# A change to a kernel

A Trainium2 kernel in raw Bass. Each change is traced through the code before it is run; then its result is given, and at the end why.

## The inputs

From the reference program:

~~~python
D_MODEL = 1024
BATCH = 1
SEQ = 512
DEPTH = 1
D_MIX = D_MODEL
D_A = D_MIX // 2
D_B = D_MIX - D_A
CHUNK = 128
H_A = 4
HD_A = D_A // H_A
H_B = 4
HD_B = D_B // H_B
CONV_W = 31
D_FF = 4 * D_MODEL
IN_COLS = 2 * D_A + 2 * D_B
EPS = 1e-6
HEAD_DIM = 64
DSA_HEADS = 8
DIFF_HEADS = 4
DIFF_DIM = 64
IDX_HEADS = 8
IDX_DIM = 64
TOPK_MAX = 256
D_FF_2 = 4 * D_MODEL
ROPE_THETA = 10000.0
Q_BLOCK = 128
NEG = -1e30
DSA_W = DSA_HEADS * HEAD_DIM
DIFF_W = DIFF_HEADS * 2 * DIFF_DIM
MIX_W = DSA_W + DIFF_W
IN_SIZES = (DSA_W, DSA_W, DSA_W,
            IDX_HEADS * IDX_DIM, IDX_DIM, IDX_HEADS,
            DIFF_W, DIFF_W, DIFF_W)
IN_COLS_2 = int(sum(IN_SIZES))
SPLIT_POINTS = tuple(int(v) for v in np.cumsum(IN_SIZES)[:-1])
f32 = jnp.float32
_drawn_inputs = setup_inputs
def setup_inputs(seed=0):
    out = dict(first_inputs(seed))
    for name, value in second_inputs(seed + 1).items():
        if name != "x":
            out[name + "_2"] = value
    return out
def setup_inputs(seed=0):
    import zlib
    import numpy as np
    out = dict(_drawn_inputs(seed))
    spreads = {}
    factors = {'sgu_ln_g': 9.54,
     'sgu_ln_b': 23.607,
     'conv_ln_b': 3.391,
     'g_post_mix_2': 3.989,
     'g_pre_mlp_2': 12.617,
     'g_post_mlp_2': 45.136,
     'g_diff_sub_2': 12.129,
     'lambda_q1_2': 43.528,
     'lambda_k1_2': 200.0,
     'lambda_q2_2': 2.781,
     'sgu_b': 3.059}
    for name, (base, spread) in spreads.items():
        noise = np.random.default_rng([zlib.crc32(name.encode()), seed]).standard_normal(out[name].shape)
        drawn = base * np.exp(spread * noise) if base else spread * noise
        out[name] = __import__('jax').numpy.asarray(drawn.astype(out[name].dtype))
    for name, factor in factors.items():
        out[name] = (out[name] * factor).astype(out[name].dtype)
    return out
~~~

## The kernel

This version passes the check below. Parts that the changes do not touch are left out, as marked.

~~~python
from contextlib import ExitStack
import math
import numpy as np
import concourse.bass as bass
from concourse import mybir
F32 = mybir.dt.float32
F32R = mybir.dt.float32r
ALU = mybir.AluOpType
ACT = mybir.ActivationFunctionType
P = 128
D = 1024
S = 512
KT = D // P
TB = S // P
FF = 4 * D
FT = FF // P
FH = FT // 2
# ... lines 18 to 25 left out
DIFF_HEADS = 4
# ... lines 27 to 31 left out
ATT_SCALE = 64 ** -0.5
SLOTS = 4
WARM_MIDDLE = 2
Q = S // 2
EARLY = slice(0, Q)
LATE = slice(Q, S)
# ... lines 38 to 42 left out
C_FF1 = C_OUT1 + 8
C_IDXK = C_FF1 + 4 * FH
# ... lines 45 to 49 left out
C_QK = C_VA + 4
C_OUT2 = C_QK + 8
C_FF2 = C_OUT2 + 8
CHUNKS = C_FF2 + 4 * FH
E_V, E_U, E_OUT1 = 8, 12, 16
E_FF1 = E_OUT1 + 16
E_P2 = E_FF1 + 2 * FH
E_VD = E_P2 + 13
E_VA = E_VD + 4
E_QK = E_VA + 4
E_OUT2 = E_QK + 8
E_FF2 = E_OUT2 + 16
TURNED_NORMS = (0, 5, 9)
DIFF_TILES = DIFF_HEADS * TB
# ... lines 64 to 72 stand in the diff
OUT2_BANKS = (0, 6, 2, 3)
X1_BANKS = (4, 5, 6, 3)
QK_BANKS = (0, 1, 2, 0, 1, 2, 0, 2)
QK_EVICTED = (0, 0, 0, 1, 2, 3, 4, 6)
MOVES_AFTER = {C_QK + 10: 6, C_QK + 12: 7, C_QK + 13: 8, C_QK + 15: 9}
def part_at(n):
# ... lines 79 to 88 left out
def tile_of(n):
    if n < DIFF_TILES:
        return True, n // TB, n % TB
    return False, (n - DIFF_TILES) // TB, n % TB
LATER = slice(P, S)
def rope_tokens(g):
    return LATER if g < 2 else slice(0, S)
def score_columns(n):
    tb = n % TB
    return slice(P, 3 * P) if tb == 1 else slice(0, (tb + 1) * P)
def turns_to(n):
    return n + 1 if n < DIFF_TILES else DIFF_TILES + 2 * (n - DIFF_TILES + 1)
def turns_of(n):
    return range(1 if n < DIFF_TILES else 2)
# ... lines 103 to 111 left out
NROWS = S + 4 * HD
PAIR_RUNS = ((C_FF1 + PLAIN, PLAIN, FH // 2 - PLAIN // 2), (C_FF1 + 2 * FH, FH, FH // 2),
             (C_FF2 + PLAIN, 2 * FH + PLAIN, FH // 2 - PLAIN // 2),
             (C_FF2 + 2 * FH, 3 * FH, FH // 2))
# ... lines 116 to 130 left out
def evacuations(f):
    return E_FF1 + f if f < 2 * FH else E_FF2 + f - 2 * FH
def square_bank(p):
    return 3 if p in (pairs_of(2)[-1], pairs_of(3)[-1]) else 5
def build(nc, a):
    ctx = ExitStack()
    with ctx:
# ... lines 138 to 146 left out
        def sem(name):
            return ctx.enter_context(nc.semaphore(name))
# ... lines 149 to 159 left out
        uh = sb("uh", [P, FH, S], F32R)
        ul_at = place[0]
        ul = sb("ul", [P, FH, S], F32R)
# ... lines 163 to 194 left out
        sums0 = sb("sums0", [P, DIFF_TILES])
        scaled_eps = sb("scaled_eps", [P, DIFF_TILES])
# ... lines 197 to 199 left out
        half = FH // 2 * S * 4
# ... lines 201 to 207 left out
        rows = at("rows", [P, NROWS], F32, behind)
# ... lines 209 to 245 left out
        kept = [tmb[0], tmb[1], rb, vd[:, 2]]
        head_squares, head_means, head_roots, head_factors = (
            at(name, [P, DIFF_TILES], F32, behind + 16384 + 64 * i)
            for i, name in enumerate(("head_squares", "head_means", "head_roots", "head_factors")))
# ... lines 250 to 300 left out
        tables_scaled, rope_step, rope_ready = sem("tables_scaled"), sem("rope_step"), sem("rope_ready")
        rope_moved = [sem("rope_moved_even"), sem("rope_moved_odd")]
        ki_ready, ki_moved, wi_transposed, wnat_ready = (
            sem("ki_ready"), sem("ki_moved"), sem("wi_transposed"), sem("wnat_ready"))
        logit_done, relu_out, score_step, top_step = (
            sem("logit_done"), sem("relu_out"), sem("score_step"), sem("top_step"))
        scores_done, shifted, exp_done, probs_ready, turned, pT_ready, pv_done, o_kept = (
# ... lines 308 to 315 stand in the diff
        post_loaded, x4_turned, x4_moved, rows_done, last_added = (
            sem("post_loaded"), sem("x4_turned"), sem("x4_moved"), sem("rows_done"),
            sem("last_added"))
        x4_saved = [sem(f"x4_saved{i}") for i in range(4)]
        first_squares, first_bias, first_gained, last_squares, last_root, last_factor, last_gained, first_scaled = (
            sem("first_squares"), sem("first_bias"), sem("first_gained"), sem("last_squares"), sem("last_root"),
            sem("last_factor"), sem("last_gained"), sem("first_scaled"))
# ... lines 323 to 344 left out
        def _(sp):
# ... lines 346 to 372 left out
            moving = (C_OUT2 - 1) // SLOTS
# ... lines 374 to 385 left out
            load_range(SLOTS, C_FF1 + PLAIN + SLOTS)
            load_behind_pairs(0)
            load_range(C_FF1 + FH + SLOTS, C_FF1 + 2 * FH + SLOTS)
            load_behind_pairs(1)
            load_range(C_FF1 + 3 * FH + SLOTS, moving * SLOTS)
# ... lines 391 to 395 left out
            load_range((moving + 3) * SLOTS, C_FF2 + PLAIN + SLOTS)
            load_behind_pairs(2)
            load_range(C_FF2 + FH + SLOTS, C_FF2 + 2 * FH + SLOTS)
            load_behind_pairs(3)
            load_range(C_FF2 + 3 * FH + SLOTS, CHUNKS)
            def store(t, d):
                ds = slice(512 * d, 512 * d + 512)
# ... lines 403 to 413 left out
        def _(pool):
# ... lines 415 to 429 left out
            def high(c):
                nc.gpsimd.tensor_scalar(wh[c][:], raw[c][:], 1.0, 1.0, ALU.mult, ALU.mult).then_inc(high_ready, 1)
# ... lines 432 to 435 left out
            for i in range(4):
                quarter = slice(256 * i, 256 * i + 256)
                if i < 2:
                    nc.gpsimd.tensor_scalar(wh[0][:, quarter], raw[0][:, quarter], 1.0, 1.0, ALU.mult, ALU.mult
# ... lines 440 to 447 left out
            nc.gpsimd.tensor_scalar(wh[1][:, 512:], raw[1][:, 512:], 1.0, 1.0, ALU.mult, ALU.mult).then_inc(high_ready, 1)
# ... lines 449 to 460 left out
            def split_rounds(first, last):
                with pool.Fori(first, last) as i:
                    for c in range(SLOTS):
                        pool.wait_ge(raw_loaded[c], i * 16 + 16)
                        pool.wait_ge(chunk_done, i * SLOTS + (c - SLOTS + 1))
                        pool.sem_inc(slot_open, 1)
                        high(c)
                        pool.wait_ge(high_ready, i * SLOTS + (c + 1))
                        low(c)
            def split_chunk(n):
                pool.wait_ge(raw_loaded[n % SLOTS], 16 * (n // SLOTS + 1))
                pool.wait_ge(chunk_done, n - SLOTS + 1)
# ... lines 473 to 478 stand in the diff
                nc.gpsimd.tensor_tensor(gpad[:, j, PAD:], gpad[:, j, PAD:], tmb[j][:], ALU.mult).then_inc(glu_ready, 1)
            def head_low(h):
                pool.wait_ge(mixb_high, h + 1)
                nc.gpsimd.tensor_tensor(ul[:, 4 + h], tmb[2 + h % 2][:], uh[:, 4 + h].bitcast(F32), ALU.subtract
                                        ).then_inc(mixb_low, 1)
            pool_taps = [0]
# ... lines 485 to 520 left out
            for n in range(SLOTS, C_FF1):
                split_chunk(n)
                for job in after_chunk.get(n, ()):
                    job()
            def split_pair(p):
# ... lines 526 to 534 left out
                nc.gpsimd.tensor_scalar(high_a[:], a[:], 1.0, 1.0, ALU.mult, ALU.mult).then_inc(high_ready, 1)
# ... lines 536 to 541 left out
                nc.gpsimd.tensor_scalar(high_b[:, 0:512], b[:, 512:], 1.0, 1.0, ALU.mult, ALU.mult
# ... lines 543 to 546 left out
            def split_pairs(run):
# ... lines 548 to 550 left out
                for c in range(SLOTS):
                    n = n0 + c
                    pool.wait_ge(raw_loaded[n % SLOTS], 16 * (n // SLOTS + 1))
                    if c < 3:
                        pool.wait_ge(product_done, 6 * p + 2 * c + 2)
                    else:
                        pool.wait_ge(chunk_done, n0)
                        pool.wait_ge(ul_ready, f0)
# ... lines 559 to 569 stand in the diff
                if n == C_FF2 + 3:
                    x4_squares()
            for n in range(second_round * SLOTS + SLOTS, C_FF2 + PLAIN):
                split_chunk(n)
            split_pairs(2)
            for n in range(C_FF2 + FH + SLOTS, C_FF2 + 2 * FH):
                split_chunk(n)
            split_pairs(3)
            for n in range(C_FF2 + 3 * FH + SLOTS, CHUNKS):
                split_chunk(n)
# ... lines 580 to 584 left out
        def _(pe):
# ... lines 586 to 593 left out
            def chunk_transposed(s, out, mh, ml, operand=None, tiles0=0, start=True, stop=True, hooks={},
                                 tokens=slice(0, S)):
                for k in range(8):
                    if operand is not None:
                        pe.wait_ge(operand[0], operand[1] + k + 1)
                    ks = slice(k * P, k * P + P)
# ... lines 600 to 604 left out
            def group_natural(n0, b0, before, between=()):
                for j in range(4):
                    s = (n0 + j) % SLOTS
                    pe.wait_ge(split_ready, n0 + j + 1)
                    for t in range(TB):
                        out = bank[(b0 + t) % 4][:]
                        ts = slice(t * P, t * P + P)
                        if j == 0:
                            pe.wait_ge(evacuated, before + t + 1)
                        for kk in range(2):
                            k = 2 * j + kk
                            ws = slice(kk * 512, kk * 512 + 512)
                            high, low = wh[s][:, ws], wl[s][:, ws]
                            mm(out, xh[:, k, ts], high, start=k == 0, stop=False)
                            mm(out, xh[:, k, ts], low, start=False, stop=False)
                            last = mm(out, xl[:, k, ts], high, start=False, stop=k == 7)
# ... lines 621 to 639 left out
            def several(n0, banks, tiles0, between=None, evacuated_before=None, lag=0, begun=0):
                for turn in range(8 + lag * (len(banks) - 1)):
                    for c, b in enumerate(banks):
# ... lines 643 to 646 left out
                        ks = slice(k * P, k * P + P)
# ... lines 648 to 669 left out
            def norm_sums(i, src, which, ready, count, src2=None):
# ... lines 671 to 675 left out
                        last = nc.tensor.transpose(NB[:, t * P:t * P + P], src[:, t * P:t * P + P], ident[:])
                    else:
                        last = mm(NB[:, t:t + 1], src[:, t * P:t * P + P], inv[:, which:which + 1],
                                  start=True, stop=True)
                if src2 is not None:
                    for t in range(TB):
                        last = mm(NB[:, 4 + t:5 + t], src2[:, t * P:t * P + P], inv[:, which:which + 1],
# ... lines 683 to 689 stand in the diff
                    pe.wait_ge(o_kept, DIFF_HEADS)
                else:
                    pe.wait_ge(xl_ready, 3 * KT + 1 + 2 * (h - 2))
                for t in range(TB):
                    ts = slice(t * P, t * P + P)
                    last = nc.tensor.transpose(head_bank[h][:, ts], kept[h][:, ts], ident[:])
                last.then_inc(head_turned, 1)
            def norm_sums_last(i, count):
                pe.wait_ge(bc_used, i)
                pe.wait_ge(xl_ready, 3 * KT + DIFF_HEADS)
                mean = inv[:, 0:1].to_broadcast([P, P])
# ... lines 701 to 709 left out
            def spread(out, r):
                for t in range(TB):
                    last = nc.tensor.transpose(out[:, t * P:t * P + P], r[:, t:t + 1].to_broadcast([P, P]), ident[:])
# ... lines 713 to 741 left out
            def first_chunk():
                for k in range(KT):
                    ks = slice(k * P, k * P + P)
# ... lines 745 to 754 left out
            def chunk_highs_first(c, between=None):
# ... lines 756 to 759 left out
                for k in range(KT):
                    ks = slice(k * P, k * P + P)
# ... lines 762 to 795 left out
            def out1_highs(o, ks):
# ... lines 797 to 803 left out
                for k in ks:
                    pe.wait_ge(mixa_high, k + 1)
                    ws = slice(k * 256 + o % 2 * P, k * 256 + o % 2 * P + P)
                    mm(bank[o % 4][:], wh[n % SLOTS][:, ws], uh[:, k], start=k == 0, stop=False)
                    mm(bank[o % 4][:], wl[n % SLOTS][:, ws], uh[:, k], start=False, stop=False)
            def out1_lows(o):
                n = C_OUT1 + o // 2
                for k in range(4):
                    pe.wait_ge(mixa_low, k + 1)
                    ws = slice(k * 256 + o % 2 * P, k * 256 + o % 2 * P + P)
                    last = mm(bank[o % 4][:], wh[n % SLOTS][:, ws], ul[:, k], start=False, stop=k == 3)
                last.then_inc(chunk_done if o % 2 else first_even_done, 1)
            def out1_heads(o, ks):
                for k in ks:
# ... lines 818 to 823 left out
                    ws = slice(i * P, i * P + P)
# ... lines 825 to 830 left out
            def out1_last(o):
# ... lines 832 to 839 left out
                ws = slice(o * P, o * P + P)
# ... lines 841 to 869 left out
            def feed_first(c0, e0, xl0, i, squares, between=None):
                together = 3
                if c0 == C_FF2:
                    high_halves(c0, range(together), xl0, e0 - 4)
                several(c0, range(together), xl0, between, evacuated_before=e0 - 4, begun=c0 == C_FF2)
# ... lines 875 to 880 left out
            def product(out, slot, part, mh, ml):
                for k in range(4):
                    ks = slice(512 * part + k * P, 512 * part + k * P + P)
# ... lines 884 to 942 left out
            def feed_forward(h, c0):
# ... lines 944 to 946 left out
                dn0 = c0 + 2 * FH * h + FH
                for c in range(4):
# ... lines 949 to 952 left out
                    chunk_transposed((dn0 + c) % SLOTS, bank[4 + o][:], uh, ul, tiles0=8 * kk,
                                     operand=(ul_ready, h * FH + 8 * kk) if o == 0 else None,
# ... lines 955 to 963 left out
            feed_first(C_FF1, E_FF1, KT, 5, 2 * KT, lambda turn: out1_last(4 + turn) if turn < 4 else None)
            feed_forward(0, C_FF1)
            feed_forward(1, C_FF1)
            def project(n, u, operand=None, hooks={}, tokens=slice(0, S)):
# ... lines 968 to 974 left out
            def logits(i0):
                for i in range(i0, i0 + 4):
# ... lines 977 to 988 left out
                    r = slice(64 * (h % 2), 64 * (h % 2) + 64)
# ... lines 990 to 1012 left out
            def scores(n):
# ... lines 1014 to 1020 left out
                if n in (DIFF_TILES, DIFF_TILES + 2 * TB):
                    for half_moved in rope_moved:
                        pe.wait_ge(half_moved, 16 * 8 * (4 if n == DIFF_TILES else 5))
                q, k = (qd, kd) if diff else (qa, ka)
                for m in (n, n + 1) if tb == 0 else (n,):
                    tb = m % TB
                    for e in range(2):
                        if n and m == n:
                            pe.wait_ge(shifted, 2 * n + e - 1)
                        r = slice(64 * e, 64 * e + 64)
                        mm(bank[4 + e][:, score_columns(m)], q[r, h, tb * P:tb * P + P], k[r, h, 0:(tb + 1) * P],
                           start=True, stop=True).then_inc(scores_done, 1)
            def turn(n):
                diff, h, tb = tile_of(n)
                for e in turns_of(n):
                    pe.wait_ge(probs_ready, turns_to(n - 1) + e + 1)
                    if n == DIFF_TILES and e == 1:
# ... lines 1038 to 1045 left out
            def values(n):
                diff, h, tb = tile_of(n)
                t = slice(tb * P, tb * P + P)
# ... lines 1049 to 1063 left out
                for j in range(tb + 1):
                    b = slice(j * P, j * P + P)
# ... lines 1066 to 1073 left out
            def out2_part(o, k, slot, out):
                pe.wait_ge(xl_ready, 3 * KT + (k + 4) % 8 + 1)
                ws = slice(k % 4 * 256 + o % 2 * P, k % 4 * 256 + o % 2 * P + P)
                return three(out[:], wh[slot][:, ws], wl[slot][:, ws], xh[:, k], xl[:, k], k % 4 == 0, k % 4 == 3)
            def out2_piece(piece):
                o, k = divmod(piece, 4)
                n = C_OUT2 + o // 2
# ... lines 1081 to 1092 left out
            def project_part(c, k0, k1):
# ... lines 1094 to 1097 left out
                for k in range(k0, k1):
                    ks = slice(k * P, k * P + P)
# ... lines 1100 to 1117 left out
            def out2(m, ks):
                n = C_OUT2 + 4 + m
# ... lines 1120 to 1141 left out
            def rows_group(n0, h, d):
# ... lines 1143 to 1145 left out
                for j in range(tail):
# ... lines 1147 to 1149 left out
                    if j == 0 and d == 1:
                        pe.wait_ge(evacuated, E_FF2 + (h + 1) * FH)
                    for t in order:
                        ts = slice(t * P, t * P + P)
# ... lines 1154 to 1161 left out
                        for kk in range(2):
                            f = 2 * j + kk
                            ws = slice(kk * 512, kk * 512 + 512)
                            if d == 0 and t == order[0]:
                                pe.wait_ge(ul_ready, 2 * FH + h * FH + f + 1)
                            high, low = wh[s][:, ws], wl[s][:, ws]
                            mm(out, uh[:, f, ts], high, start=f == 0, stop=False)
                            mm(out, uh[:, f, ts], low, start=False, stop=False)
                            last = mm(out, ul[:, f, ts], high, start=False, stop=f == 15)
# ... lines 1171 to 1173 left out
                for t in range(TB):
                    ts = slice(t * P, t * P + P)
                    for j in range(tail, 8):
                        s = (n0 + j) % SLOTS
                        pe.wait_ge(split_ready, n0 + j + 1)
                        for kk in range(2):
                            f = 2 * j + kk
                            ws = slice(kk * 512, kk * 512 + 512)
                            high, low = wh[s][:, ws], wl[s][:, ws]
                            mm(bank[t][:], uh[:, f, ts], high, start=False, stop=False)
                            mm(bank[t][:], uh[:, f, ts], low, start=False, stop=False)
                            last = mm(bank[t][:], ul[:, f, ts], high, start=False, stop=f == 15)
                    if tail < 8:
                        last.then_inc(rows_done, 1)
            for h in range(2):
                if h == 0:
                    feed_first(C_FF2, E_FF2, 4 * KT, 9, 6 * KT)
                for p in pairs_of(2 + h):
                    pair(p)
                for d in range(2):
                    rows_group(C_FF2 + 2 * FH * h + FH + 8 * d, h, d)
        @block.scalar
        def _(act):
# ... lines 1197 to 1201 left out
            def norm_sd(i):
                if i in TURNED_NORMS:
                    act.wait_ge(totals_ready, TURNED_NORMS.index(i) + 1)
                    A(sd[:, 0:TB], totals[:], ACT.Sqrt, scale=1.0 / D, bias=eps[:, 0:1]).then_inc(sd_ready, 1)
# ... lines 1206 to 1212 left out
            def norm_rb(i, out):
                act.wait_ge(bc_done, i + 1)
                A(out[:], NB[:], ACT.Copy).then_inc(bc_used, 1)
            squares = [0]
            def square(src, scale=1.0):
# ... lines 1218 to 1220 left out
                A(sq[i % 2][:], src, ACT.Square, scale=scale).then_inc(sq_ready, 1)
# ... lines 1222 to 1224 left out
            for k in range(KT):
                act.wait_ge(x_loaded[k], 16)
                A(xh[:, k], x[:, k], ACT.Copy, scale=col("norm1", k)).then_inc(xh_ready, 1)
                if k == 3:
                    act.wait_ge(raw_loaded[0], 16)
                    A(wh[0][:, 512:], raw[0][:, 512:], ACT.Copy).then_inc(high_ready, 1)
            act.wait_ge(raw_loaded[1], 16)
            A(wh[1][:, 0:512], raw[1][:, 0:512], ACT.Copy).then_inc(scalar_high, 1)
# ... lines 1233 to 1238 left out
            act.dma_start(rows[:], a["rows"].partition_broadcast(P)).then_inc(rows_loaded, 16)
# ... lines 1240 to 1245 left out
            def head_in(h):
# ... lines 1247 to 1251 left out
                A(cm[:, h % 2], bank[4][:], ACT.Copy).then_inc(cm_ready, 1)
            def head_out(h):
# ... lines 1254 to 1259 left out
                A(out[:], tmp[2 + h % 2][:], ACT.Silu, scale=col("conv_g", h), bias=col("conv_lb", h)
                  ).then_inc(silu_ready, 1)
                act.wait_ge(silu_ready, h + 1)
                A(uh[:, 4 + h], out[:], ACT.Copy).then_inc(mixb_high, 1)
# ... lines 1264 to 1266 left out
            def v_gelu(t):
# ... lines 1268 to 1271 left out
                A(vg[:, t], bank[t][:], ACT.Gelu, scale=rn1[:, t:t + 1]).then_inc(evacuated, 1)
            def a_high(h):
                act.wait_ge(mix_used, h + 1)
                A(uh[:, h], bank[h][:], ACT.Copy).then_inc(mixa_high, 1)
            def conv_start(j):
                act.wait_ge(glu_ready, j + 1)
                for t in (first_tap[j], first_tap[j] + 1):
# ... lines 1279 to 1281 left out
                    if t == first_tap[j]:
                        A(conv_acc[acc][:], src, ACT.Identity, scale=w, bias=col("conv_b", j)).then_inc(conv_started, 1)
                    else:
                        A(conv_acc[acc][:], src, ACT.Copy, scale=w).then_inc(conv_started, 1)
            def tap(t):
# ... lines 1287 to 1291 left out
                A(out[:], gpad[:, 3, t:t + S], ACT.Copy, scale=col("conv_w", 3 * TAPS + t)).then_inc(tap_ready, 1)
# ... lines 1293 to 1305 left out
            for t in range(TB):
                A(vg[:, t], vg[:, t], ACT.Identity, scale=mvs[:, t, 3:4], bias=mvs[:, t, 4:5]).then_inc(v_normed, 1)
# ... lines 1308 to 1337 left out
            for k in range(KT):
                act.wait_ge(x1_ready, k + 1)
                A(two(xh[:, k]), by_token(x1_bank[k % 4][:]), ACT.Copy, scale=col("norm2", k)).then_inc(xh_ready, 1)
                A(two(x[:, k]), by_token(x1_bank[k % 4][:]), ACT.Copy).then_inc(x1_kept, 1)
                act.wait_ge(x1_kept, k + 1)
                square(x[:, k])
            def scaled_parts(k, gain):
                if k:
                    act.wait_ge(t_ready, 4 * k - 2)
                A(bank[4][:, EARLY], x[:, k % 4, EARLY], ACT.Copy, scale=col(gain, k % 4)).then_inc(scaled_part, 1)
                act.wait_ge(t_ready, 4 * k)
                A(bank[5][:, EARLY], x[:, 4 + k % 4, LATE], ACT.Copy, scale=col(gain, 4 + k % 4)
                  ).then_inc(scaled_part, 1)
            def t_round(k):
                act.wait_ge(t_made, 4 * k + 4)
                for t, src in enumerate((bank[4][:, EARLY], bank[4][:, LATE], bank[5][:, EARLY], bank[5][:, LATE])):
                    A(t_high[t][:, k % 4], src, ACT.Copy).then_inc(t_rounded, 1)
            def sum_round(p, i):
# ... lines 1356 to 1361 left out
                A(wh[slot_of(p, role)][:, 512 * part:512 * part + 512], bank[7 - made % 2][:], ACT.Copy
                  ).then_inc(sum_rounded, 1)
            def keep_product(p):
# ... lines 1365 to 1367 left out
                A(two(first_product(p)), by_token(product_bank(p, 0)), ACT.Copy).then_inc(product_kept, 1)
            def raise_tile(p, i):
# ... lines 1370 to 1373 left out
                A(uh[:, f % FH], pair_buffer(p, i), ACT.Square).then_inc(uh_ready, 1)
# ... lines 1375 to 1413 left out
            plain_tiles(C_FF1, 0, 5, 0, pairs_of(0)[0], "norm2")
# ... lines 1415 to 1420 left out
            act.wait_ge(chunk_done, C_FF1 + 3 * FH)
# ... lines 1422 to 1424 left out
            for k in range(KT):
                act.wait_ge(down_out, 8 + k + 1)
                A(xh[:, k], x[:, k], ACT.Copy, scale=fgp[:, k:k + 1]).then_inc(xh_ready, 1)
                square(x[:, k])
                square(x[:, k], scale=col("final", k))
# ... lines 1430 to 1450 left out
            A(wnat[:, 1:].rearrange("p a b -> p (a b)"), bank[6][:, 32:P], ACT.Copy).then_inc(wnat_ready, 1)
# ... lines 1452 to 1462 left out
            def natural(dst, n0, before):
                for t in range(TB):
# ... lines 1465 to 1468 left out
                    A(dst[:, t], bank[(1 + t) % 4][:], ACT.Copy, scale=rn1[:, t:t + 1]).then_inc(evacuated, 1)
# ... lines 1470 to 1481 left out
            def exp(n):
                diff, h, tb = tile_of(n)
                N = (tb + 1) * P
                for e in range(2):
# ... lines 1486 to 1488 left out
                    A(probs[slot][:, 0:N], probs[slot][:, 0:N], ACT.Exp, scale=-1.0, bias=soft[:, slot:slot + 1],
                      accum_out=total).then_inc(exp_done, 1)
            def keep_turned(n):
# ... lines 1492 to 1497 left out
                if n == DIFF_TILES:
                    act.wait_ge(pv_done, DIFF_TILES)
                for e in turns_of(n):
                    act.wait_ge(turned, turns_to(n - 1) + e + 1)
                    A(pT[n % 2][e][:, 0:N], bank[turn_bank[e]][:, 0:N], ACT.Copy).then_inc(pT_ready, 1)
            def keep_output(h):
# ... lines 1504 to 1507 left out
                A(kept[h][:], bank[1 if h == 3 else 6][:], ACT.Copy).then_inc(o_kept, 1)
            def square_output(h):
# ... lines 1510 to 1512 left out
                for t in range(TB):
                    ts = slice(t * P, t * P + P)
                    n = TB * h + t
                    A(sq[h % 2][:, ts], kept[h][:, ts], ACT.Square, accum_out=head_squares[:, n:n + 1]).then_inc(head_sq, 1)
            def head_root(b):
                heads = HEAD_BATCHES[b]
# ... lines 1519 to 1530 stand in the diff
                A(xh[:, 4 + h], head_bank[h][:], ACT.Copy, scale=diff_gain[:, 0:1]).then_inc(xh_ready, 1)
            def step(n):
                if 0 <= n < TILES:
                    keep_turned(n)
                if n == 18:
                    head_root(1)
# ... lines 1537 to 1539 left out
                if n == DIFF_TILES:
# ... lines 1541 to 1543 left out
                for piece in pieces_at(n):
                    o, k = divmod(piece, 4)
                    if k == 3:
                        if o % 2:
                            act.wait_ge(chunk_done, C_OUT2 + o // 2 + 1)
                        else:
                            act.wait_ge(even_out_done, o // 2 + 1)
                        A(two(ym[:, o]), by_token(bank[(2, 7)[o % 2]][:]), ACT.Copy).then_inc(evacuated, 1)
                if ends_head and n < DIFF_TILES:
# ... lines 1553 to 1562 stand in the diff
                    A(xh[:, pair], bank[(6, 1)[pair % 2]][:], ACT.Copy).then_inc(xh_ready, 1)
            for n in range(-2, TILES + 1):
                step(n)
            A(soft[:, 0:1], eps[:, 0:1], ACT.Sqrt).then_inc(table_loaded, 1)
            for k in range(KT):
                if k == KT - 1:
                    act.wait_ge(half_evacuated, 1)
# ... lines 1570 to 1575 left out
                else:
                    act.wait_ge(evacuated, E_OUT2 + 8 + k + 1)
                    if k == 0:
                        act.wait_ge(head_sq, 4 + DIFF_TILES)
                    square(ym[:, k])
                A(ym[:, k], ym[:, k], ACT.Copy, scale=col("post_mix", k)).then_inc(ym_gained, 1)
            def keep_x4(k):
                act.wait_ge(xl_ready, 4 * KT + k + 1)
                if k:
                    A(x[:, k], x4_bank[k % 3][:], ACT.Copy).then_inc(x4_kept, 1)
                else:
                    A(quarters(x[:, 0], 0), quarters(x4_bank[0][:], 0), ACT.Copy).then_inc(x4_half_kept, 1)
                    A(quarters(x[:, 0], 1), quarters(bank[3][:], 1), ACT.Copy).then_inc(x4_kept, 1)
                    act.wait_ge(x4_half_kept, 1)
            for k in range(KT):
                if k == 0:
                    act.wait_ge(x4_begun, 1)
                    A(quarters(xh[:, 0], 0), quarters(x4_bank[0][:], 0), ACT.Copy, scale=col("pre_mlp", 0)).then_inc(x4_half_high, 1)
                    act.wait_ge(x4_ready, 1)
                    A(quarters(xh[:, 0], 1), quarters(bank[3][:], 1), ACT.Copy, scale=col("pre_mlp", 0)).then_inc(xh_ready, 1)
                else:
                    act.wait_ge(x4_ready, k + 1)
                    A(xh[:, k], x4_bank[k % 3][:], ACT.Copy, scale=col("pre_mlp", k)).then_inc(xh_ready, 1)
# ... lines 1599 to 1607 left out
            plain_tiles(C_FF2, 2 * FH, 9, 4, pairs_of(2)[0], "pre_mlp")
# ... lines 1609 to 1617 left out
            act.wait_ge(chunk_done, C_FF2 + 2 * FH)
            pair_tiles(3)
            act.wait_ge(chunk_done, C_FF2 + 3 * FH)
# ... lines 1621 to 1626 left out
            for i, t in enumerate(ROW_ORDER[2]):
                act.wait_ge(down_out, 16 + 2 * TB + i + 1)
                A(tmp[t][:], y0[:, t], ACT.Square, scale=row_scale[:, t:t + 1], accum_out=row_squares[:, t:t + 1]).then_inc(first_squares, 1)
            def last_rows(t):
                act.wait_ge(last_added, t + 1)
                A(tmb[t][:], y1[:, t], ACT.Square, scale=row_scale[:, t:t + 1],
# ... lines 1633 to 1635 left out
                A(sd[:, t:t + 1], row_squares[:, 4 + t:5 + t], ACT.Sqrt, scale=row_weight_mean[:, t:t + 1],
                  bias=row_bias[:, t:t + 1]
                  ).then_inc(last_root, 1)
            def first_rows(t):
                act.wait_ge(last_factor, t + 1)
                act.wait_ge(first_gained, t + 1)
                A(y0[:, t] if t < TB - 1 else bank[7][:], y0[:, t], ACT.Copy, scale=row_factor[:, t:t + 1]
# ... lines 1643 to 1647 left out
        def _(dve):
# ... lines 1649 to 1654 left out
            def mul(out, p, q):
                return V.tensor_tensor(out, p, q, ALU.mult)
# ... lines 1657 to 1667 left out
            def low_part(k, src, gain):
                dve.wait_ge(xh_ready, lows[0] + 1)
                V.scalar_tensor_tensor(out=two(xl[:, k]), in0=src, scalar=gain, in1=two(xh[:, k].bitcast(F32)),
                                       op0=ALU.mult, op1=ALU.subtract).then_inc(xl_ready, 1)
# ... lines 1672 to 1676 left out
            def lam_products():
                link(mul(tmp[0][:, 0:HD], rows[:, ROW_LAM:ROW_LAM + HD], rows[:, ROW_LAM + HD:ROW_LAM + 2 * HD]))
                V.reduce_sum(nlam[:, 0:1], tmp[0][:, 0:HD], mybir.AxisListType.X).then_inc(lam_dots, 1)
                link(mul(tmp[1][:, 0:HD], rows[:, ROW_LAM + 2 * HD:ROW_LAM + 3 * HD], rows[:, ROW_LAM + 3 * HD:]))
# ... lines 1681 to 1721 left out
            def conv(taps):
                for i in range(steps[0], steps[0] + taps):
# ... lines 1724 to 1735 left out
                    if at_start == 0:
                        ins = V.tensor_scalar(acc, src, w, col("conv_b", j), ALU.mult, ALU.add)
                    elif at_start == 1:
                        ins = V.tensor_scalar(acc, src, w, None, ALU.mult)
                    else:
                        out = (conv_o if t % 2 else conv_a)[:, j % 2] if t >= TAPS - 2 else acc
                        ins = V.scalar_tensor_tensor(out=out, in0=src, scalar=w, in1=acc, op0=ALU.mult, op1=ALU.add)
# ... lines 1743 to 1752 left out
            def head_scale(h):
                dve.wait_ge(bc_done, h + 2)
                if h >= 2:
                    dve.wait_ge(silu_ready, h - 1)
                mul(tmp[2 + h % 2][:], cm[:, h % 2], NB[:]).then_inc(bc_used, 1)
# ... lines 1758 to 1766 left out
            def v_factors():
# ... lines 1768 to 1770 left out
                V.tensor_scalar(mvs[:, :, 4:5], mvs[:, :, 5:6], -1.0, None, ALU.mult).then_inc(v_factor, 1)
            def shift_of_mix():
                dve.wait_ge(mix_sums, 1)
                dve.wait_ge(rows_loaded, 16)
                for h in range(4):
                    hs = slice(h * P, h * P + P)
                    V.scalar_tensor_tensor(out=mix_shift[:, h], in0=NB[:, hs], scalar=col("sgu_lb", h),
                                           in1=rows[:, ROW_BS + h * P:ROW_BS + h * P + P],
                                           op0=ALU.mult, op1=ALU.add).then_inc(mix_shifts, 1)
            def shifted_mix(h):
# ... lines 1781 to 1783 left out
                V.scalar_tensor_tensor(out=out, in0=out, scalar=col("sgu_g", h),
                                       in1=mix_shift[:, h].unsqueeze(1).to_broadcast([P, TB, P]),
                                       op0=ALU.mult, op1=ALU.add).then_inc(mix_shifted, 1)
# ... lines 1787 to 1836 left out
            head_scale(0)
# ... lines 1838 to 1874 left out
            head_scale(1)
# ... lines 1876 to 1884 left out
            head_scale(2)
# ... lines 1886 to 1891 left out
            head_scale(3)
# ... lines 1893 to 1916 left out
            def t_sums(k, part, gain):
# ... lines 1918 to 1920 left out
                def scaled_less(out, src, gain, other):
                    V.scalar_tensor_tensor(out=out, in0=src, scalar=gain, in1=other, op0=ALU.mult, op1=ALU.subtract
# ... lines 1923 to 1958 left out
            def weight_rest(p, i):
                role, part, made = ((1, 1, 2), (1, 0, 1), (2, 0, 4), (2, 1, 3))[i]
                slot, at = slot_of(p, role), slice(512 * part, 512 * part + 512)
# ... lines 1962 to 1999 left out
            def rest_of_tile(f, src):
                dve.wait_ge(square_ready, f + 1)
                V.tensor_tensor(ul[:, f % FH], src, uh[:, f % FH].bitcast(F32), ALU.subtract).then_inc(ul_ready, 1)
# ... lines 2003 to 2060 left out
            plain_run(C_FF1, 5, 0, pairs_of(0)[0], "norm2")
# ... lines 2062 to 2065 left out
            for k in range(KT):
                scaled_down(k, C_FF1 + FH, 0)
# ... lines 2068 to 2075 left out
            link(V.tensor_scalar(diff_gain[:], col("diff_g", 0), 1.0 - LAM_INIT, None, ALU.mult))
            mul(fgp[:], col("final", 0, 8), col("pre_mix", 0, 8)).then_inc(gain_ready, 1)
            dve.wait_ge(gain_ready, 1)
            for k in range(KT):
                scaled_down(k, C_FF1 + 3 * FH, 8)
                low_part(k, two(x[:, k]), fgp[:, k:k + 1])
                if k == 0:
                    dve.wait_ge(uh_ready, 2 * FH)
# ... lines 2084 to 2111 left out
            V.scalar_tensor_tensor(out=two(tmp[3][64:96, :]), in0=by_token(b0[64:96, :]), scalar=IDX_SCALE, in1=two(rb[64:96, :]),
                                   op0=ALU.mult, op1=ALU.mult).then_inc(evacuated, 1)
# ... lines 2114 to 2145 left out
            def index_scores(i0):
                for i in range(i0, i0 + 4):
# ... lines 2148 to 2151 left out
                    if h == 0:
                        dve.wait_ge(wnat_ready, 1)
                        ins = V.tensor_scalar(work[:, tb, 0:N], relus[i % 4][:, 0:N], w, None, ALU.mult)
                    else:
                        dve.wait_ge(score_step, i)
                        ins = V.scalar_tensor_tensor(out=work[:, tb, 0:N], in0=relus[i % 4][:, 0:N], scalar=w,
                                                     in1=work[:, tb, 0:N], op0=ALU.mult, op1=ALU.add)
# ... lines 2159 to 2176 left out
            def top_mask():
                dve.wait_ge(top_step, marks[0])
                for tb in range(1, TB):
                    N = (tb + 1) * P
                    V.tensor_scalar(work[:, tb, 0:N], work[:, tb, 0:N], TAKEN / 2, NEG, ALU.is_gt, ALU.mult
                                    ).then_inc(top_step, 1)
                dve.wait_ge(top_step, marks[0] + 3)
            def x3_scale(k):
                if k == 0:
                    dve.wait_ge(bc_used, 8)
                V.scalar_tensor_tensor(out=x[:, k], in0=x[:, k], scalar=col("final", k), in1=rb2[:],
                                       op0=ALU.mult, op1=ALU.mult).then_inc(x3_ready, 1)
# ... lines 2189 to 2207 left out
            def shift(n):
# ... lines 2209 to 2213 left out
                for e in range(2):
                    slot = 2 * (n % 3) + e
                    dve.wait_ge(scores_done, 2 * (n + (tb == 0)) + e + 1)
                    V.tensor_tensor_reduce(out=probs[slot][:, 0:N], in0=bank[4 + e][:, score_columns(n)], in1=m,
                                           scale=-ATT_SCALE, scalar=3e38, op0=ALU.add, op1=ALU.min,
                                           accum_out=soft[:, slot:slot + 1]).then_inc(shifted, 1)
            def normalise(n):
# ... lines 2221 to 2227 left out
                if diff:
# ... lines 2229 to 2231 left out
                    link(V.tensor_scalar(soft[:, f + 1:f + 2], total, nlam[:, 5:6], soft[:, f:f + 1], ALU.mult, ALU.mult))
                    V.scalar_tensor_tensor(out=p, in0=probs[slot + 1][:, 0:N], scalar=soft[:, f + 1:f + 2],
                                           in1=p, op0=ALU.mult, op1=ALU.add).then_inc(probs_ready, 1)
                    if tb == TB - 1:
                        totals = sums0[:, n - 3:n + 1]
                        V.scalar_tensor_tensor(out=scaled_eps[:, n - 3:n + 1], in0=totals, scalar=EPS, in1=totals,
                                               op0=ALU.mult, op1=ALU.mult).then_inc(eps_scaled, 1)
                else:
                    for e in range(2):
# ... lines 2241 to 2243 left out
                        V.tensor_scalar(p, p, soft[:, f + e:f + e + 1], None, ALU.mult).then_inc(probs_ready, 1)
            def head_mean(b):
                heads = HEAD_BATCHES[b]
                tiles = slice(TB * heads[0], TB * heads[-1] + TB)
                dve.wait_ge(head_sq, 4 + TB * (heads[-1] + 1))
                dve.wait_ge(eps_scaled, heads[-1] + 1)
                V.scalar_tensor_tensor(out=head_means[:, tiles], in0=head_squares[:, tiles], scalar=1.0 / P,
                                       in1=scaled_eps[:, tiles], op0=ALU.mult, op1=ALU.add).then_inc(means_ready, 1)
            def head_factor(b):
                heads = HEAD_BATCHES[b]
                tiles = slice(TB * heads[0], TB * heads[-1] + TB)
                dve.wait_ge(roots_ready, b + 1)
                V.reciprocal(head_factors[:, tiles], head_roots[:, tiles]).then_inc(factors_ready, 1)
# ... lines 2257 to 2312 left out
            for k in range(KT):
                if k % 2:
                    dve.wait_ge(chunk_done, C_OUT2 + 4 + k // 2 + 1)
# ... lines 2316 to 2380 left out
            V.tensor_scalar(row_weight_mean[:], row_weight[:], 1.0 / D, None, ALU.mult).then_inc(row_scaled, 1)
# ... lines 2382 to 2427 left out
            def row_result(t):
                dve.wait_ge(last_gained, t + 1)
                dve.wait_ge(last_factor, t + 1)
                V.scalar_tensor_tensor(out=x4rows[:, t, 512:], in0=bank[t][:], scalar=row_factor[:, t:t + 1],
                                       in1=x4rows[:, t, 512:], op0=ALU.mult, op1=ALU.add).then_inc(result, 1)
# ... lines 2433 to 2442 left out
def kernel(**inputs):
# ... lines 2444 to 2449 left out
    def tiles(w, n):
# ... lines 2451 to 2484 left out
    rows = [f["sgu_b"], f["lambda_q1_2"], f["lambda_k1_2"], f["lambda_q2_2"],
# ... lines 2486 to 2507 left out
~~~

## The check

Each version is built for the chip and then run in the instruction-level simulator with its race detector on. The run must end, and the outputs must be finite and agree with the reference within bounds. A version can fail by a data race, a semaphore race, a deadlock, NaN or inf, wrong values, a read of memory that it has not written, or a refusal by the build. The simulator fills memory that was never written with NaN and refuses most reads of bytes that still belong to an earlier tile.

## Change 1, to the kernel above

~~~diff
--- before.py
+++ after.py
@@ -64,9 +64,8 @@
 PAIRS = HEADS // 2
 TILES = DIFF_TILES + PAIRS * TB
 HEAD_BATCHES = (range(0, 3), range(3, 4))
-MEANS_AT = {14: 0, 17: 1}
-FACTORS_AT = {15: 0, 18: 1}
-SCALED_AT = {15: 0, 16: 1, 17: 2, 19: 3}
+MEANS_AT = {13: 0, 17: 1}
+FACTORS_AT = {14: 0, 18: 1}
 TURN_AT = {16: 0, 17: 1, 18: 2, 20: 3}
 HIGH_AT = {17: 0, 18: 1, 19: 2, 21: 3}
 PIECES = {19: 1, 20: 1, 21: 1, 27: 2, 30: 2, 31: 2, 32: 2}
@@ -308,8 +307,9 @@
             sem("scores_done"), sem("shifted"), sem("exp_done"), sem("probs_ready"), sem("turned"),
             sem("pT_ready"), sem("pv_done"), sem("o_kept"))
         lam_exp, eps_scaled = sem("lam_exp"), sem("eps_scaled")
-        means_ready, roots_ready, factors_ready, head_scaled, head_turned = (
-            sem("means_ready"), sem("roots_ready"), sem("factors_ready"), sem("head_scaled"), sem("head_turned"))
+        means_ready, roots_ready, factors_ready, head_scaled, last_head_scaled, head_turned = (
+            sem("means_ready"), sem("roots_ready"), sem("factors_ready"), sem("head_scaled"), sem("last_head_scaled"),
+            sem("head_turned"))
         ym_gained, y_scaled, x4_ready, x4_kept, x4_begun, x4_half_high, x4_half_low, x4_half_kept, half_evacuated, half_square = (
             sem("ym_gained"), sem("y_scaled"), sem("x4_ready"), sem("x4_kept"), sem("x4_begun"), sem("x4_half_high"),
             sem("x4_half_low"), sem("x4_half_kept"), sem("half_evacuated"), sem("half_square"))
@@ -473,6 +473,12 @@
                 high(n % SLOTS)
                 pool.wait_ge(high_ready, n + 1)
                 low(n % SLOTS)
+            def head_scale(h):
+                tiles = slice(TB * h, TB * h + TB)
+                pool.wait_ge(factors_ready, 1)
+                rows = kept[h][:].rearrange("p (t n) -> p t n", t=TB)
+                nc.gpsimd.tensor_tensor(rows, rows, head_factors[:, tiles].unsqueeze(2).to_broadcast([P, TB, P]), ALU.mult
+                                        ).then_inc(head_scaled, 1)
             def glu(j):
                 pool.wait_ge(sig_ready, j + 1)
                 pool.wait_ge(glu_ready, j)
@@ -559,11 +565,18 @@
                     high(n % SLOTS)
                     pool.wait_ge(high_ready, n + 1)
                     low(n % SLOTS)
+            last_round = (C_OUT2 + 3) // SLOTS
             split_rounds(C_FF1 // SLOTS, (C_FF1 + PLAIN) // SLOTS)
             split_pairs(0)
             split_rounds((C_FF1 + FH) // SLOTS + 1, (C_FF1 + 2 * FH) // SLOTS)
             split_pairs(1)
-            split_rounds((C_FF1 + 3 * FH) // SLOTS + 1, (C_FF2 + 3) // SLOTS)
+            split_rounds((C_FF1 + 3 * FH) // SLOTS + 1, last_round)
+            for n in range(last_round * SLOTS, last_round * SLOTS + SLOTS):
+                split_chunk(n)
+                if n == C_OUT2 + 2:
+                    for h in HEAD_BATCHES[0]:
+                        head_scale(h)
+            split_rounds(last_round + 1, (C_FF2 + 3) // SLOTS)
             second_round = (C_FF2 + 3) // SLOTS
             for n in range(second_round * SLOTS, second_round * SLOTS + SLOTS):
                 split_chunk(n)
@@ -683,7 +696,10 @@
                                   start=True, stop=True)
                 last.then_inc(sums_done, 1)
             def head_turn(h):
-                pe.wait_ge(head_scaled, TB * (h + 1))
+                if h < 3:
+                    pe.wait_ge(head_scaled, h + 1)
+                else:
+                    pe.wait_ge(last_head_scaled, TB)
                 if h == 0:
                     pe.wait_ge(bc_used, 8)
                 elif h == 1:
@@ -1519,12 +1535,12 @@
                 tiles = slice(TB * heads[0], TB * heads[-1] + TB)
                 act.wait_ge(means_ready, b + 1)
                 A(head_roots[:, tiles], head_means[:, tiles], ACT.Sqrt).then_inc(roots_ready, 1)
-            def head_scale(h):
-                act.wait_ge(factors_ready, 1 + h // 3)
+            def last_head_scale():
+                act.wait_ge(factors_ready, 2)
                 for t in range(TB):
                     ts = slice(t * P, t * P + P)
-                    n = TB * h + t
-                    A(kept[h][:, ts], kept[h][:, ts], ACT.Copy, scale=head_factors[:, n:n + 1]).then_inc(head_scaled, 1)
+                    n = DIFF_TILES - TB + t
+                    A(kept[3][:, ts], kept[3][:, ts], ACT.Copy, scale=head_factors[:, n:n + 1]).then_inc(last_head_scaled, 1)
             def head_high(h):
                 act.wait_ge(chunk_done, C_OUT2)
                 act.wait_ge(head_turned, h + 1)
@@ -1553,10 +1569,10 @@
                     keep_output(n // 4 - 1)
                 if ends_head:
                     square_output(n // 4 - 1)
-                if n == 14:
+                if n == 13:
                     head_root(0)
-                if n in SCALED_AT:
-                    head_scale(SCALED_AT[n])
+                if n == 19:
+                    last_head_scale()
                 if n > DIFF_TILES + TB and n % TB == 1 or n == TILES:
                     pair = (n - DIFF_TILES - 1) // TB - (n != TILES)
                     act.wait_ge(pv_done, DIFF_TILES + TB * (pair + 1))
~~~

### Trace

1. The hunks in order.
   - Schedule: `MEANS_AT` and `FACTORS_AT` for batch 0 move one step earlier (13 and 14). `SCALED_AT` goes.
   - Semaphores: `last_head_scaled` is added.
   - GpSimd: a new `head_scale(h)` multiplies `kept[h]` in place by `head_factors` and increments `head_scaled` by 1.
   - GpSimd main order: one Fori run of rounds becomes a run to `last_round`, four unrolled `split_chunk` calls with a hook at `n == C_OUT2 + 2`, and a second run.
   - TensorE `head_turn`: heads 0 to 2 wait `head_scaled >= h + 1`; head 3 waits `last_head_scaled >= TB`.
   - ScalarE: `head_scale` is replaced by `last_head_scale` for head 3, and the calls in `step` change (`head_root(0)` at 13, last scale at 19).

2. Batch 0 timing. `HEAD_BATCHES[0]` is heads 0 to 2, tiles 0 to 11. `head_mean(0)` waits `head_sq >= 4 + 12` and `eps_scaled >= 3`. ScalarE calls `square_output(n // 4 - 1)` when a head ends; head 2 corresponds to n // 4 = 3, so n is 12 to 15. The line defining `ends_head` is left out. In `step`, `square_output` stands before `if n == 13: head_root(0)`, so head 2's squares are issued before this root if they fall at 12 or 13. If `ends_head` fell at 14, the root would wait on squares behind it on the same queue. Nothing printed fixes that value, so this point carries no finding.

3. Operands of the new GpSimd instruction. `kept = [tmb[0], tmb[1], rb, vd[:, 2]]`, with `head_factors` placed through `at(...)` in SBUF. Shapes: `kept[h]` viewed [128, 4, 128], factors [128, 4] unsqueezed to [128, 4, 1] and broadcast to [128, 4, 128]. There is no PSUM operand, which GpSimd could not touch according to the Trainium skill's PSUM page. The local name `rows` is bound inside the function only, so the outer `rows` tile is not rebound. The form is legal.

4. Does the GpSimd scale see written bytes? `head_factors[:, tiles]` is written by `V.reciprocal(...).then_inc(factors_ready, 1)`, awaited by `pool.wait_ge(factors_ready, 1)`. `kept[h]` is written by ScalarE before the squares that `head_mean` waited for, and the squares read it before the means. The chain squares, mean, root, factor, scale orders both the write and the read ahead of the multiply, as long as the multiply is issued.

5. Where is it issued? Only here: `if n == C_OUT2 + 2: for h in HEAD_BATCHES[0]: head_scale(h)`, inside `for n in range(last_round * SLOTS, last_round * SLOTS + SLOTS)` with `last_round = (C_OUT2 + 3) // SLOTS`. Is chunk `C_OUT2 + 2` in that round? That depends on `C_OUT2` modulo 4. With remainder 0, 2 or 3 the round contains it. With remainder 1, `C_OUT2 + 3` is itself the first chunk of the round and `C_OUT2 + 2` is the last chunk of the round before.

6. The remainder. Some constant lines (45 to 49) are left out, but the remainder follows from others.
   - `for n in range(SLOTS, C_FF1): split_chunk(n)` is followed by `split_rounds(C_FF1 // SLOTS, ...)`, so the chunks join without overlap only if `C_FF1` is a multiple of 4.
   - `C_IDXK = C_FF1 + 4 * FH` with FH = 16 adds 64: still remainder 0.
   - From `C_IDXK` to `C_OUT2` the chunks hold the second input projection. One chunk holds as much as 8 k-tiles by 128 columns (8 chunks for the 1024 columns of q and k). `IN_COLS_2` is 3 × 512 + 512 + 64 + 8 + 3 × 512 = 3656 columns: 12 + 4 + 1 + 12 = 29 chunks.
   - The evacuation constants agree: 13 (`E_VD - E_P2`) + 4 + 4 + 8 = 29.
   So `C_OUT2` has remainder 29 mod 4 = 1.

7. Cross-check with the loader. `moving = (C_OUT2 - 1) // SLOTS` is followed three rounds later by `load_range((moving + 3) * SLOTS, ...)`. With remainder 1 the moving rounds start exactly at `C_OUT2 - 1` and end before `C_OUT2 + 11 = C_FF2 + 3`. `second_round = (C_FF2 + 3) // SLOTS` is then exact too, and its hook `n == C_FF2 + 3` hits the round's first trip. Remainder 1 fits every printed use.

8. The numbers, with `C_FF1` = 24 (8 + 4 + 4 input chunks from the `E_` constants, then 8 for the output): `C_IDXK` = 88, `C_QK` = 109, `C_OUT2` = 117. `last_round` = 120 // 4 = 30. The Fori before it covers rounds up to 29, chunks to 119. The unrolled loop runs n = 120, 121, 122, 123. The hook tests n == 119: false on the first trip, the middle trips and the last. `split_rounds(31, 32)` follows, chunks 124 to 127. No chunk is skipped or split twice; the hook alone is missed.

9. Could another line call the GpSimd `head_scale`? It is new in this diff, so every call to it is an added line, and the only one is the hook. The DVE block's `head_scale` is another function with `bc_used`. ScalarE's `head_scale`, the old incrementer of `head_scaled`, is removed together with its calls. Hence nothing increments `head_scaled`.

10. The wait. `head_turn(0)` runs on TensorE from `TURN_AT = {16: 0, ...}` and does `pe.wait_ge(head_scaled, 1)`. The semaphore stays at 0. TensorE stops; `head_high(0)` on ScalarE waits `head_turned >= 1` at step 17 and stops; everything downstream needs later scores, chunks and stores. The kernel never ends.

11. Remaining places. `last_head_scale` waits `factors_ready >= 2` and increments `last_head_scaled` four times, matching `TB` = 4 in `head_turn(3)`. `split_chunk` lacks the `slot_open` increment of `split_rounds`; no waiter of it is printed, so nothing is concluded from it.

12. Weighing: the missed hook is independent of schedule and leaves a wait that no increment can meet. A race on `kept` cannot come first, since the multiply is absent. The forecast is a deadlock at TensorE's first `head_turn`.

Verdict before the run: it deadlocks (chance of passing: 4 in 100).

### Result

The version deadlocked.

~~~text
DeadlockException: Deadlock detected!
simulate(): machine quiescent with 13 timeline(s) still parked — deadlock:
  The program has branches, so an instruction said to be still to come may never run.
  Core 0: PE is stuck at I-5453 (EventSemaphore, just before kernel.py:711): head_scaled (Sem218) is 0 and must be >= 1. Nothing found on this core adds to it.
  Core 0: DVE is stuck at I-12003 (CustomDveAnt, kernel.py:2233): scores_done (Sem205) is 38 and must be >= 39. PE I-5459 (Matmult, kernel.py:602) would add 1, but comes 5 instructions after I-5453, where PE is stuck; 25 more instructions would add to it.
  Core 0: ACT is stuck at I-9349 (Activation, kernel.py:1518): turned (Sem209) is 18 and must 
~~~

## Trying a fix

Steps 5 to 10 found it: PE's I-5453, head_scaled 0 against 1, is `head_turn(0)`, whose increments the hook at chunk 119 never issues. `last_round` must be 29; a hook at 120 would also wait for chunk 116. DVE and ACT follow PE.

~~~diff
--- before.py
+++ after.py
@@ -566,5 +566,5 @@
                     pool.wait_ge(high_ready, n + 1)
                     low(n % SLOTS)
-            last_round = (C_OUT2 + 3) // SLOTS
+            last_round = (C_OUT2 + 2) // SLOTS
             split_rounds(C_FF1 // SLOTS, (C_FF1 + PLAIN) // SLOTS)
             split_pairs(0)
~~~

Rounds now run to 28, chunks 116 to 119 are unrolled, and rounds 30 and 31 follow, so the hook fires once and covers heads 0 to 2. DVE's wait for 39 scores belongs to tile 19, past the factor of step 14, so `factors_ready` should arrive. Risks are chunk 115's completion before the first turn, a possible unprinted waiter of `slot_open`, and a race on `kept` once the multiply runs. The first looks likely safe; the others weigh moderately. Chance of passing: 84 in 100.

The patched version passed the check.

The run confirms the cure in the simulator (not run on a chip): the scales are issued and the change stays whole, unrolling chunks 116 to 119. "`last_round` must be 29" holds only while the hook tests 119. "past the factor of step 14" guessed at VectorE's left-out step order. `split_chunk` now skips `slot_open` for these four chunks instead of 120 to 123, and the check accepts that. No other place needs mending.

## Why change 1 failed

A wait needs an increment that is really issued, and a hook inside a loop issues one only if the tested index lies in the loop's range. The rule comes from the code and the message. Before the change, ScalarE issued the scales at the steps listed in `SCALED_AT`, whatever the chunk numbering.

A chip would hang too (not run): the Trainium skill's page on debugging hangs lists unsatisfiable semaphore waits among the causes.

The trace in hindsight. The forecast was right. Steps 5 to 9 decided it. The chunk count in step 6 partly rested on left-out constants; the message's "Nothing found on this core adds to it" supports its remainder, the only one that misses the hook. In the patched version `(C_OUT2 + 2) // SLOTS` is the hooked chunk's own round for every remainder, so the passing run does not test the count.

Step 10 is false where it says "`head_high(0)` on ScalarE waits `head_turned >= 1` at step 17 and stops". ScalarE parks on `turned` at 18, in `keep_turned(17)`, which precedes it in `step`; its wait is `turns_to(16) + 1` = 19.

The doubt in step 2 over `ends_head` is settled: ScalarE got past step 13's root. Step 11's doubt over `slot_open` is settled for the simulator, as the patched version still splits one unrolled round without that increment.

To carry over. When work is hooked to one iteration of a loop cut out of a longer run, compute the loop's first and last index with real constants and check that the tested index lies between them, above all when the hook holds the only increment of a semaphore.
